# A change to a kernel

A Trainium2 kernel in raw Bass. Each change is traced through the code before it is run; then its result is given, and at the end why.

## The inputs

From the reference program:

~~~python
D_MODEL = 1024
BATCH = 1
SEQ = 256
DEPTH = 2
GRID_W = 64
CTX_LEN = 256
N_MIXERS = 2
N_A_LAYERS = (DEPTH + N_MIXERS - 1) // N_MIXERS
N_B_LAYERS = DEPTH // N_MIXERS
DN_ALPHA = (2.0 * DEPTH) ** 0.25
DN_BETA = (8.0 * DEPTH) ** -0.25
LN_EPS = 1e-5
CHUNK = 128
ROWS_PER_CHUNK = CHUNK // GRID_W
A_WIDTH = D_MODEL
A_HEADS = 8
A_GROUP = A_WIDTH // A_HEADS
GLA_HEADS = 4
GLA_DK = D_MODEL // 2 // GLA_HEADS
GLA_DV = D_MODEL // GLA_HEADS
GLA_QK = GLA_HEADS * GLA_DK
GLA_V = GLA_HEADS * GLA_DV
GLA_GATE_RANK = 16
GLA_TAU = 16.0
GLA_CHUNK = 64
GLA_IN = 2 * GLA_QK + 2 * GLA_V + 2 * GLA_GATE_RANK
PEER_HEADS = 8
PEER_NKEYS = 128
PEER_EXPERTS = PEER_NKEYS * PEER_NKEYS
PEER_QDIM = 128
PEER_HALF = PEER_QDIM // 2
PEER_TOPK = 16
PEER_BLOCK = 128
CHUNK_2 = 64
PE_DIM = 256
EPS = 1e-6
M_HEADS = 4
M_DK = 256
M_DV = 256
M_QK = M_HEADS * M_DK
M_V = M_HEADS * M_DV
CONV_K = 4
R_HEADS = 4
R_DK = 256
R_DV = 512
R_QK = R_HEADS * R_DK
R_V = R_HEADS * R_DV
def setup_inputs(seed=0):
    out = dict(first_inputs(seed))
    for name, value in second_inputs(seed + 1).items():
        if name != "x":
            out[name + "_2"] = value
    return out
def setup_inputs(seed=0):
    import zlib
    import numpy as np
    out = dict(_drawn_inputs(seed))
    spreads = {}
    factors = {'ctx': 3.191,
     'c_ctx': 4.461,
     'b_mod': 3.118,
     'a_norm_g': 8.0,
     'a_norm_b': 8.0,
     'a_b_s': 22.276,
     'b_w_gate': 2.992,
     'b_gate_bias': 8.0,
     'b_gn_g': 36.356,
     'conv_b_2': 8.0,
     'm_norm_g_2': 3.063,
     'r_norm_g_2': 2.778,
     'b_ff2_2': 3.299,
     'norm3_g_2': 14.737}
    for name, (base, spread) in spreads.items():
        noise = np.random.default_rng([zlib.crc32(name.encode()), seed]).standard_normal(out[name].shape)
        drawn = base * np.exp(spread * noise) if base else spread * noise
        out[name] = __import__('jax').numpy.asarray(drawn.astype(out[name].dtype))
    for name, factor in factors.items():
        out[name] = (out[name] * factor).astype(out[name].dtype)
    return out
~~~

## The kernel

This version passes the check below. Parts that the changes do not touch are left out, as marked.

~~~python
from collections import namedtuple
from math import prod
from contextlib import ExitStack, contextmanager
import numpy as np
import concourse.bass as bass
from concourse import mybir
F32 = mybir.dt.float32
F32R = mybir.dt.float32r
U32 = mybir.dt.uint32
I32 = mybir.dt.int32
ALU = mybir.AluOpType
ACT = mybir.ActivationFunctionType
AX_X = mybir.AxisListType.X
P = 128
D = 1024
DB = D // P
SEQ = 256
DEPTH = 2
# ... lines 19 to 21 left out
NC = 512
PAIR = 2
A_HEADS = 8
GLA_HEADS, GLA_DK, GLA_DV, GLA_RANK, GLA_TAU, GLA_CHUNK = 4, 128, 256, 16, 16.0, 64
GLA_QK = GLA_HEADS * GLA_DK
# ... lines 27 to 29 left out
ROW_RING, DIAG_RING = 8, 8
# ... lines 31 to 41 left out
        self.engine, self.sem, self.n = engine, sem, 0
# ... lines 43 to 62 left out
        self.high, self.low = high, low
    def part(self, *index):
        return Split(self.high[index], self.low[index])
# ... lines 66 to 81 left out
def overlay(k, *plans):
    made = []
    for plan in plans[:-1]:
        with buffers(k, **plan) as of:
            made.append(of)
    with buffers(k, **plans[-1]) as of:
        yield (*made, of)
# ... lines 89 to 102 left out
def condition(k, sem, buf):
# ... lines 104 to 109 left out
    cond_landed, acted_set, bias_landed, m_clear, sums_clear, chunk_used, taken, rows_stored = [
# ... lines 111 to 175 left out
def first_mix(k, sem, x, h, buf, given_landed, conditioned):
    H, K = PEER_HEADS, PEER_KEYS
    nc, given = k.nc, k.given
    V, S = nc.vector, nc.scalar
    LANDING, SPLITS = 4, 5
# ... lines 181 to 190 left out
    chunk_high, chunk_low, chunk_used = [sem(n) for n in ("mix_high", "mix_low", "mix_used")]
    h1_set, turned, turn_high, turn_low, acted, taken, q_taken = [
        sem(n) for n in ("h1_set", "mix_turned", "mix_turn_high", "mix_turn_low", "acted", "mix_taken", "q_taken")]
    spread_set, root_set, v_set, spatial_done, y_set, h2_set = [
        sem(n) for n in ("mix_spread", "mix_root", "v_set", "spatial_done", "mix_y_set", "h2_set")]
    scored, copied, x_normed = sem("scored"), [sem("scores_copied0"), sem("scores_copied1")], sem("x_normed")
# ... lines 197 to 256 left out
        for j, part in enumerate((4, 3)):
# ... lines 258 to 310 left out
    def pe_scores(pe, s):
        for n in range(8):
# ... lines 313 to 325 left out
            mm.then_inc(scored, 1)
# ... lines 327 to 333 left out
    def pe_passes(pe, s):
        for p in range(BLOCKS):
# ... lines 336 to 341 left out
            if p == 0:
                pe.wait_ge(turn_low, 12 * s + 4)
            if p in (32, 36):
                pe.wait_ge(turn_low, 12 * s + 6 + (p - 32) // 2)
            if p == 48:
                pe.wait_ge(turn_low, 12 * s + 12)
# ... lines 348 to 362 left out
            mm.then_inc(chunk_used, 1)
# ... lines 364 to 379 left out
    def act_turns(act, s):
        for j, t, half, at in turn_slots():
            yield at + 2
            act.wait_ge(turned, 12 * s + j + 1)
            S.copy(span_of(hT.high, t, half), turned_view(j)).then_inc(turn_high, 1)
    def act_high(act, s):
        for p in range(BLOCKS):
            n = s * BLOCKS + p
            yield max(0, SLOTS[p] - 9)
            act.wait_ge(chunk_landed[n % LANDING], 16 * (n // LANDING + 1))
            if n >= SPLITS:
                act.wait_ge(chunk_used, n + 1 - SPLITS)
            S.copy(weights.high[:, n % SPLITS], landing[:, n % LANDING]).then_inc(chunk_high, 1)
    def act_gelus(act, s):
        for g in range(4):
            yield SLOTS[DB * g + 7] + 2
            act.wait_ge(chunk_used, group_end(s, g))
# ... lines 397 to 408 left out
    def act_queries(act, s):
        for g in (6, 7):
            yield SLOTS[DB * g + 7] + 2
            act.wait_ge(chunk_used, group_end(s, g))
# ... lines 413 to 416 left out
    def score_copies(engine, copy, s, mine):
        for n in range(mine, 8, 2):
            g, t, pair = n // 4, n // 2 % 2, n % 2
            yield score_slot(s, n) + 2
            engine.wait_ge(scored, 8 * s + n + 1)
            first = ((2 * s + t) * H + 4 * g + 2 * pair) * 2 * K
            copy(scores[:, first:first + 4 * K], k.psum[:, 6 + n % 2, :]).then_inc(copied[mine], 1)
# ... lines 424 to 433 left out
    def dve_turns(dve, s):
        for j, t, half, at in turn_slots():
            yield at + 3
            dve.wait_ge(turn_high, 12 * s + j + 1)
            V.tensor_tensor(span_of(hT.low, t, half), turned_view(j), span_of(hT.high, t, half).bitcast(F32), ALU.subtract)\
                .then_inc(turn_low, 1)
# ... lines 440 to 479 left out
    def dve_gates(dve, s):
        for n, (t, half, at) in enumerate(SPATIAL):
# ... lines 482 to 488 left out
            last.then_inc(y_set, 1)
# ... lines 490 to 501 left out
    def dve_out(dve, step, s):
        for g in (4, 5):
            span = slice((g - 4) * NC, (g - 3) * NC)
            for t in range(2):
# ... lines 506 to 508 left out
                dve.wait_ge(chunk_used, group_end(s, g))
# ... lines 510 to 553 left out
    def wait_done(engine):
        engine.wait_ge(chunk_used, 2 * BLOCKS)
        engine.wait_ge(scored, 16)
        engine.wait_ge(x_normed, 4)
    def wait_banks_free(engine):
        for n in range(2):
            engine.wait_ge(copied[n], 8)
# ... lines 561 to 565 left out
def second_mix(k, sem, x, h, buf, before, chosen):
    H, DV, QK, K = GLA_HEADS, GLA_DV, GLA_QK, PEER_KEYS
    nc, given = k.nc, k.given
    V, S = nc.vector, nc.scalar
    w_in, w_out, w_q = given["b_w_in"][0], given["b_w_out"][0], given["p_w_q"][1]
    LAT_LANDING, LAT_SPLITS = 3, 3
# ... lines 572 to 581 stand in the diff
    chunk_landed = [sem(f"gla_landed{n}") for n in range(3)]
    g2_landed, m_rows_landed = [[sem(f"{name}{s}") for s in range(2)] for name in ("g2_landed", "gla_m_rows_landed")]
    n_rows_landed, masks_landed, wg_landed, w2_landed, late_landed, g1_landed, keys_landed = [
# ... lines 585 to 587 left out
    chunk_high, chunk_low, chunk_used, lat_taken, pass_done = [
        sem(n) for n in ("gla_high", "gla_low", "gla_used", "lat_taken", "gla_pass_done")]
    spread_set, root_set, h1_set, turned, turn_high, turn_low, act_taken, dve_taken = [
# ... lines 591 to 595 left out
    ctx_sums, ctx_exp, ctx_keys, state_sums, state_set, decay_sums, decay_set, far_set = [
        sem(n) for n in ("ctx_sums", "ctx_exp", "ctx_keys", "state_sums", "state_set", "decay_sums", "decay_set", "far_set")]
    unit_sums, unit_exp, unit_keys, unit_turned, q_copied, k_copied, unit_scores, att_set, updates, stepped, o_done, o_set = [
        sem(n) for n in ("unit_sums", "unit_exp", "unit_keys", "unit_turned", "q_copied", "k_copied", "unit_scores",
                         "att_set", "unit_updates", "stepped", "o_done", "o_set")]
    y_set, y_inverse_set, y_scaled, h2_set, q_rows_set, q_turned, q_taken, scored = [
        sem(n) for n in ("gla_y_set", "y_inverse_set", "y_scaled", "gla_h2_set", "q_rows_set", "q_turned", "gla_q_taken",
                         "gla_scored")]
    copied = sem("gla_copied")
# ... lines 605 to 608 left out
    ctxT, landing, slots, ctx_kk, ctx_e, ctx_g, ctx_state, ctx_wg, ctx_wg_split, ctx_low, ctx_w2, ctx_masks = (
        buf.ctxT, buf.landing, buf.slots, buf.ctx_kk, buf.ctx_e, buf.ctx_g, buf.ctx_state, buf.ctx_wg, buf.ctx_wg_split,
        buf.ctx_low, buf.ctx_w2, buf.ctx_masks)
    lat_rows, ctx_rows, n_rows, late, g1_row, q_rows, peer_q, scores, keys, spare = (
# ... lines 613 to 616 left out
    after, before_, every = [ctx_masks[:, n, :] for n in range(3)]
# ... lines 618 to 628 left out
    def wait_pass(engine, p):
        of = PASSES[p][0]
        if p == LAST[of]:
            engine.wait_ge(chunk_used, LAT_BLOCKS + 4 * (of + 1))
        else:
            engine.wait_ge(pass_done, sum(1 for n in range(p + 1) if n not in LAST))
# ... lines 635 to 644 left out
    def pool(pool):
        pool.wait_ge(chosen.rows_used, chosen.rows)
# ... lines 647 to 656 left out
    def sync(sp):
        before.wait_tokens_free(sp)
        sp.dma_start(lat_rows[:, 0, :], row(0, 0, 5)).then_inc(g2_landed[0], 16)
        for j, part in enumerate((1, 0)):
# ... lines 661 to 666 left out
        for j, part in enumerate((1, 0)):
# ... lines 668 to 683 left out
        for n in range(COUNT):
            matrix, first = GROUPS[n // 4]
            if n >= LANDING:
                sp.wait_ge(chunk_low, LAT_BLOCKS + n + 1 - LANDING)
            sp.dma_start(landing[:, n % LANDING, :, :],
                         matrix[n % 4 * PAIR * P:(n % 4 + 1) * PAIR * P, first:first + NC]
                         .rearrange("(b p) n -> p b n", p=P)).then_inc(chunk_landed[n % LANDING], 16)
# ... lines 691 to 693 left out
            if n == 5:
                sp.wait_ge(chosen.rows_used, chosen.rows)
                for i, name in enumerate(("gla_after", "gla_before", "gla_every")):
                    sp.dma_start(ctx_masks[:, i, :], given[name]).then_inc(masks_landed, 16)
            if n == 6:
                sp.wait_ge(h1_set, 4)
                for j, part in enumerate((4, 3)):
                    sp.dma_start(late[:, j, :], row(1, 0, part)).then_inc(late_landed, 16)
                for j, name in enumerate(("ln_g", "ln_b")):
                    sp.dma_start(late[:, 2 + j, :], given[name][1, 0].partition_broadcast(P)).then_inc(late_landed, 16)
# ... lines 704 to 708 left out
        sp.wait_ge(chunk_low, LAT_BLOCKS + COUNT)
    def turn_tile(pe, source, t, first):
        for quad in range(2):
            j = first + quad
            if j == 0:
                before.wait_banks_free(pe)
            if j >= 2:
                pe.wait_ge(turn_low, j - 1)
            for b in range(4):
                mine = source[:, t, (4 * quad + b) * P:(4 * quad + b + 1) * P]
                to = k.psum[:, turned_bank(j), b * P:(b + 1) * P]
                mm = nc.tensor.transpose(to, mine, k.ident[:, :])
            mm.then_inc(turned, 1)
    def gates_low(pe, tokens, split, bank, n):
        pe.wait_ge(wg_low, n + 1)
        pe.wait_ge(turn_low, 4 + 4 * n)
# ... lines 725 to 759 left out
    def pe_lat_passes(pe):
        for p in range(LAT_BLOCKS):
# ... lines 762 to 773 left out
            mm.then_inc(chunk_used, 1)
    def pe_units(pe):
        for u, (d, t) in enumerate(UNITS):
# ... lines 777 to 825 left out
            mm.then_inc(o_done, 1)
    def pe_context(pe):
# ... lines 828 to 830 left out
        turn_tile(pe, h, 2, 4)
    def tensor_beside(pe):
        return [Aside(work(pe)) for work in (pe_latent, pe_lat_passes, pe_units, pe_context)]
    def tensor(pe):
        def one_pass(p, pairs=range(4)):
            of, t = PASSES[p]
            tokens = ctxT if t >= 2 else latT_late
            bank = p % 2
            for pair in pairs:
                n = 4 * of + pair
                pe.wait_ge(chunk_low, LAT_BLOCKS + n + 1)
# ... lines 842 to 848 stand in the diff
            if pairs[-1] == 3 and p != LAST[of]:
                mm.then_inc(pass_done, 1)
# ... lines 851 to 859 stand in the diff
        pe.wait_ge(low_set, 4)
        gates_z(2, ctx_low, ctx_w2, (3, 4))
        gates_z(3, ctx_low, ctx_w2, (5, 6))
        for p in (2, 3, 4):
            pe.wait_ge(act_taken, p - 1)
            one_pass(p)
# ... lines 866 to 868 left out
        matmul(k, k.psum[:, 2, :], every, ctx_g_of(0, 3), False, True).then_inc(ctx_sums, 1)
        matmul(k, k.psum[:, 3, :], after, ctx_g_of(0, 3), True, True).then_inc(ctx_sums, 1)
        matmul(k, k.psum[:, 4, :], before_, ctx_g_of(1, 2), True, True).then_inc(ctx_sums, 1)
        matmul(k, k.psum[:, 5, :], before_, ctx_g_of(1, 3), True, False)
        matmul(k, k.psum[:, 5, :], every, ctx_g_of(1, 2), False, True).then_inc(ctx_sums, 1)
        pe.wait_ge(act_taken, 4)
        one_pass(5)
        for d in range(2):
            pe.wait_ge(ctx_keys, 2 * d + 2)
# ... lines 878 to 883 left out
        for d in range(2):
            pe.wait_ge(state_set, d + 1)
            for t in (1, 0):
                for a in range(H):
                    mm = nc.tensor.matmul(k.psum[:, 2 * (1 - t) + a // 2, a % 2 * DV:(a % 2 + 1) * DV],
                                          far[:, d, t, a, :], ctx_state[:, d, a * DV:(a + 1) * DV],
# ... lines 890 to 903 stand in the diff
                pe.wait_ge(q_taken, i - 1)
            for a in range(4):
# ... lines 906 to 912 stand in the diff
            for pair in range(2):
                if i:
                    pe.wait_ge(copied, 2 * i + pair - 1)
                for a in range(2):
                    mm = matmul(k, k.psum[:, 4 + pair, a * 2 * K:(a + 1) * 2 * K],
                                peer_q[:, 4 * (of - 5) + 2 * pair + a, t * P:(t + 1) * P], keys[:, :], True, True)
                mm.then_inc(scored, 1)
# ... lines 920 to 945 stand in the diff
            S.copy(scores[:, first:first + 4 * K], k.psum[:, 4 + pair, :]).then_inc(copied, 1)
    def turned_view(j):
        return k.psum[:, turned_bank(j), :].rearrange("p (b t) -> p b t", b=4)
    def act_turn(act, j, to, t):
        act.wait_ge(turned, j + 1)
        S.copy(tile_of(to.high, t, j), turned_view(j)).then_inc(turn_high, 1)
# ... lines 952 to 954 left out
    def act_wg(act, wg, split, n):
        act.wait_ge(wg_landed, 32 * (n + 1))
        S.copy(split.high[:, :, :], wg[:, :, :]).then_inc(wg_high, 1)
    def act_low(act, low, bank, n):
        act.wait_ge(ones_set, 1 + n)
        act.wait_ge(low_sums, n + 1)
        for lo in (0, 32):
            S.copy(low[lo:lo + GLA_RANK, :], k.psum[lo:lo + GLA_RANK, bank, 0:SEQ]).then_inc(low_set, 1)
    def act_z(act, g, t, first, banks):
        for j, bank in enumerate(banks):
            act.wait_ge(z_done, first + j + 1)
            S.copy(g[:, t % 2, j * QK:(j + 1) * QK], k.psum[:, bank, :]).then_inc(z_set, 1)
# ... lines 967 to 998 left out
    def act_lat_high(act):
        for p in range(LAT_BLOCKS):
            yield lat_slot(p) - 4
            act.wait_ge(chunk_landed[p % LAT_LANDING], 16 * (p // LAT_LANDING + 1))
            if p >= LAT_SPLITS:
                act.wait_ge(chunk_used, p + 1 - LAT_SPLITS)
            S.copy(lat_weights.high[:, p % LAT_SPLITS], lat_landing[:, p % LAT_LANDING]).then_inc(chunk_high, 1)
    def act_lat_take(act):
        for group in range(len(LAT_GROUPS)):
            yield lat_slot(DB * group + 7) + 2
            act.wait_ge(chunk_used, DB * (group + 1))
# ... lines 1010 to 1020 left out
    def act_units(act):
        for u, (d, t) in enumerate(UNITS):
# ... lines 1023 to 1037 left out
            else:
                act.wait_ge(o_done, u)
            from_ = k.psum[:, 6, :].rearrange("p (a t) -> p a t", a=H)
            for c in range(2):
                lo = c * GLA_CHUNK
                last = S.copy(qT[:, c, :, lo:lo + GLA_CHUNK], from_[:, :, lo:lo + GLA_CHUNK])
# ... lines 1044 to 1052 left out
            if u in (0, 1):
                yield base + 21
                act.wait_ge(o_done, u + 1)
                for half in range(2):
                    last = S.copy(y[:, t, half * NC:(half + 1) * NC], k.psum[:, 2 + half, :])
                last.then_inc(o_set, 1)
    def high(act, n):
# ... lines 1060 to 1068 stand in the diff
                last = S.activation(to[:, b], landing[:, n % LANDING, b], ACT.Copy, scale=gain[:, at:at + 1])
            last.then_inc(chunk_high, 1)
        else:
            S.copy(to[:, :, :], landing[:, n % LANDING]).then_inc(chunk_high, 1)
    def act_context(act):
        yield 503
        for j in (4, 5):
            act_turn(act, j, ctxT, 2)
# ... lines 1077 to 1083 left out
    def scalar(act):
        def take(p):
            of, t = PASSES[p]
            wait_pass(act, p)
            if of == 0:
                S.copy(ctx_kk[:, t - 2, :], k.psum[:, p % 2, :]).then_inc(act_taken, 1)
            else:
                S.copy(v[:, t, (of - 1) * NC:of * NC], k.psum[:, p % 2, :]).then_inc(act_taken, 1)
        def y_root_scale(j):
# ... lines 1093 to 1099 left out
            last.then_inc(y_scaled, 1)
        def last_root(j):
            t = 1 - j
            act.wait_ge(spread_set, 7 + j)
            S.activation(x_root[:, t:t + 1], x_spread[:, t:t + 1], ACT.Sqrt).then_inc(root_set, 1)
        act.wait_ge(chosen.rows_used, chosen.rows)
# ... lines 1106 to 1117 left out
        take(1)
# ... lines 1119 to 1123 left out
        take(2)
        for n in (10, 11):
            high(act, n)
        take(3)
        for n in (12, 13):
            high(act, n)
        take(4)
        for n in range(4):
            act.wait_ge(ctx_sums, n + 1)
            S.activation(ctx_e[:, n, :], k.psum[:, 2 + n, :], ACT.Exp).then_inc(ctx_exp, 1)
        high(act, 14)
        take(5)
        for n in (15, 16, 17):
            high(act, n)
        for d in range(2):
            act.wait_ge(state_sums, d + 1)
# ... lines 1140 to 1183 stand in the diff
        dve.wait_ge(chosen.places_set, 8)
        step.settle()
        gain_rows(step, m_of[s](0), m_of[s](1), n_rows[:, 0, :], n_rows[:, 1, :], spare)
# ... lines 1187 to 1219 left out
    def dve_turn(dve, j, to, t):
        dve.wait_ge(turn_high, j + 1)
        V.tensor_tensor(tile_of(to.low, t, j), turned_view(j), tile_of(to.high, t, j).bitcast(F32), ALU.subtract)\
            .then_inc(turn_low, 1)
# ... lines 1224 to 1303 left out
    def dve_units(dve, step):
        yield UNIT_FIRST - 2
        dve.wait_ge(chunk_used, LAT_BLOCKS)
        V.memset(qT[:, :, :, :], 0.0).then_inc(unit_clear, 1)
        V.memset(att[:, :, :, :], 0.0).then_inc(unit_clear, 1)
        for u, (d, t) in enumerate(UNITS):
# ... lines 1310 to 1326 left out
            if u:
                dve.wait_ge(o_done, u)
# ... lines 1329 to 1331 left out
            for n in range(UPDATES[u][1] - UPDATES[u][0]):
# ... lines 1333 to 1336 left out
                for a in range(H):
                    of, span = k.psum[:, 6 + a // 2, a % 2 * DV:(a % 2 + 1) * DV], slice(a * DV, (a + 1) * DV)
# ... lines 1339 to 1344 left out
            if u in (2, 3):
                yield base + 22
                dve.wait_ge(o_done, u + 1)
# ... lines 1348 to 1350 left out
                    last = V.tensor_tensor(to, to, k.psum[:, 2 + half, :], ALU.add)
                last.then_inc(o_set, 1)
    def low_part(dve, n):
# ... lines 1354 to 1360 stand in the diff
                last = V.scalar_tensor_tensor(to.low[:, b], landing[:, n % LANDING, b], gain[:, at:at + 1],
                                              to.high[:, b].bitcast(F32), ALU.mult, ALU.subtract)
            last.then_inc(chunk_low, 1)
        else:
            V.tensor_tensor(to.low[:, :, :], landing[:, n % LANDING], to.high[:, :, :].bitcast(F32), ALU.subtract)\
                .then_inc(chunk_low, 1)
    def dve_context(dve, step):
# ... lines 1368 to 1372 left out
        for j in (4, 5):
            dve_turn(dve, j, ctxT, 2)
        for n in range(2):
            yield 507 + 3 * n
            low_part(dve, n)
    def vector_beside(dve, step):
        return [Aside(work(dve, step)) for work in (dve_latent, dve_lat_low, dve_units, dve_context)]
    def vector(dve, step, first_pick):
        def context_keys():
            for n in range(4):
# ... lines 1383 to 1385 left out
                V.tensor_tensor(ctx_e[:, n, :], ctx_e[:, n, :], ctx_kk[:, t - 2, :], ALU.mult).then_inc(ctx_keys, 1)
        def out(j):
            t = 1 - j
            dve.wait_ge(o_done, 5 + j)
# ... lines 1390 to 1392 left out
        def read_out(j):
# ... lines 1394 to 1407 left out
            last.then_inc(y_set, 1)
            dve.wait_ge(root_set, 5 + j)
            dve.wait_ge(y_set, j + 1)
            V.reciprocal(y_inverse[:, t, :], y_root[:, t, :]).then_inc(y_inverse_set, 1)
        def take(p):
            of, t = PASSES[p]
            span = slice((of - 3) * NC, (of - 2) * NC)
            part = h[:, 3, p % 2 * NC:(p % 2 + 1) * NC]
            wait_pass(dve, p)
            if p == 6:
# ... lines 1418 to 1424 stand in the diff
        def last_norm(j):
            t = 1 - j
            step.settle()
            step.mark(V.bn_aggr(x_moments[:, t, :], x_stats[:, t, :, :]))
            step.settle()
            V.tensor_scalar(x_spread[:, t:t + 1], x_moments[:, t, 1:2], LN_EPS, None, ALU.add).then_inc(spread_set, 1)
            step.mark(V.scalar_tensor_tensor(h[:, t, :], x[:, t, :], x_moments[:, t, 0:1], late[:, 0, :], ALU.subtract, ALU.mult))
            dve.wait_ge(root_set, 7 + j)
            step.mark(V.reciprocal(x_inverse[:, t:t + 1], x_root[:, t:t + 1]))
            step.settle()
            V.scalar_tensor_tensor(h[:, t, :], h[:, t, :], x_inverse[:, t:t + 1], late[:, 1, :], ALU.mult, ALU.add)\
# ... lines 1436 to 1449 stand in the diff
        magnitudes(dve, ctx_g, ctx_e, 4, (3, 4, 5, 6))
        low_part(dve, 8)
        gate_logs(dve, ctx_g, ctx_e, 4, 4)
        for n in range(9, 14):
            low_part(dve, n)
        context_keys()
        for n in range(14, 17):
            low_part(dve, n)
# ... lines 1458 to 1464 stand in the diff
            dve_turn(dve, j, ctxT, 1)
        out(1)
# ... lines 1467 to 1495 stand in the diff
    def scores_ready(dve, n):
        if n == 31:
# ... lines 1498 to 1500 left out
    def x_norm(step, t):
        step.settle()
        step.mark(V.scalar_tensor_tensor(x[:, t, :], x[:, t, :], x_moments[:, t, 0:1], late[:, 2, :], ALU.subtract, ALU.mult))
        step.settle()
        step.mark(V.scalar_tensor_tensor(x[:, t, :], x[:, t, :], x_inverse[:, t:t + 1], late[:, 3, :], ALU.mult, ALU.add))
    def wait_used(engine):
        engine.wait_ge(chunk_used, LAT_BLOCKS + COUNT)
    def wait_picks_free(engine):
        engine.wait_ge(turned, 12)
# ... lines 1510 to 1517 stand in the diff
    mixed.scores_ready, mixed.x_norm, mixed.wait_used = scores_ready, x_norm, wait_used
    return mixed
# ... lines 1520 to 1524 left out
def experts(k, sem, layer, tiles, h, scores, m):
# ... lines 1526 to 1528 left out
    V, S = k.nc.vector, k.nc.scalar
# ... lines 1530 to 1533 left out
    rows, diag = m.rows, m.diag
# ... lines 1535 to 1540 left out
    e.places_set, e.rows_used, e.summed, e.rows, e.first_tile = places_set, rows_used, summed, k.rows_gathered, first_tile
# ... lines 1542 to 1626 left out
    def whole(picking):
        for _ in picking:
# ... lines 1629 to 1663 left out
    def empty(act, t):
        act.wait_ge(rows_used, first_row + (t + 1) * H * TK)
        S.copy(h[:, tiles[t], :], total_of(t).rearrange("p b n -> p (b n)")).then_inc(summed, 1)
# ... lines 1667 to 1712 left out
LANDING, SPLITS, BIAS_ROWS = 6, 4, 3
# ... lines 1714 to 1717 left out
    for part in PARTS:
# ... lines 1719 to 1737 left out
def load_chunk(k, sp, ahead, n):
    layer, c = n // N_CHUNKS, CHUNKS[n % N_CHUNKS]
    given, part = k.given, c.part
    if part.name in IN_STARTS:
# ... lines 1742 to 1746 left out
    sp.dma_start(ahead.landing[:, n % LANDING, :, :],
                 matrix[c.pair * PAIR * P:(c.pair + 1) * PAIR * P, g * NC:(g + 1) * NC].rearrange("(b p) n -> p b n", p=P))\
      .then_inc(ahead.chunk_landed[n % LANDING], 16)
# ... lines 1750 to 1753 left out
def second_block(k, x, out, ahead):
    H = HEADS
    nc, given = k.nc, k.given
    V, S = nc.vector, nc.scalar
    at = IN_AT
    END = DEPTH * N_CHUNKS
    with ExitStack() as ctx:
        def sem(name):
            return ctx.enter_context(nc.semaphore(name))
# ... lines 1763 to 1768 left out
        chunk_high, chunk_low, chunk_used = sem("chunk_high"), sem("chunk_low"), sem("chunk_used")
        dve_step = sem("dve_step")
        spread_set, root_set, x_inverse_set, norm_rows, turned, turn_high, turn_low = [
# ... lines 1772 to 1778 left out
        head_scores, logs_set, probs_set, head_weighed, head_sums, den_set, y_set = [
# ... lines 1780 to 1790 left out
        pair, turned_rows, gates_in = [P, SPLITS, PAIR, NC], [P, DB, SEQ], [P, DEPTH, DB, GATE_ROWS]
# ... lines 1792 to 1818 left out
        (rows, li, fg, spare), (w_pe, pT), rv = share(
            dict(rows=[P, 4, P + SEQ], li=[P, SEQ], fg=[P, SEQ], spare=[P, SEQ]), dict(w_pe=[P, 2, D], pT=[P, 2, SEQ]),
            dict(rv=[P, 2, 2 * D]))
# ... lines 1822 to 1835 left out
        def _(sp):
# ... lines 1837 to 2025 left out
        def _(pe):
# ... lines 2027 to 2225 left out
        def _(act):
            asides = [Aside(work(act)) for work in (act_tail, act_rows, act_biases, act_conv, act_gates, act_heads, act_retention, act_splits_r)]
            def high(n):
                act.wait_ge(chunk_landed[n % LANDING], 16 * (n // LANDING + 1))
                if n >= SPLITS:
                    act.wait_ge(chunk_used, n + 1 - SPLITS)
                S.copy(weights.high[:, n % SPLITS], landing[:, n % LANDING]).then_inc(chunk_high, 1)
# ... lines 2233 to 2411 left out
        def dve_heads(dve, step):
            for layer in range(DEPTH):
                for a in range(H + 1):
# ... lines 2415 to 2439 left out
                    if a >= 1:
                        yield base + 2
                        dve.wait_ge(y_set, layer * H + of + 1)
# ... lines 2443 to 2587 left out
        def _(dve):
# ... lines 2589 to 2593 left out
            for n in range(END + 4):
                if FIRST <= n < END:
                    dve_low(dve, n)
                if n in ENDS and ENDS[n][1].part.name != "ff1":
                    layer, c = ENDS[n]
                    dve.wait_ge(chunk_used, n - c.part.lag + 1)
# ... lines 2600 to 2602 left out
def first_block(k, x, h, ahead):
    TK, K, H = PEER_TOPK, PEER_KEYS, PEER_HEADS
    nc, given = k.nc, k.given
    V, S = nc.vector, nc.scalar
    def gap(units):
        return [P, int(units * D)]
    with cleared(k) as (ctx, sem):
        m0, m1, m2, m3, m4 = Kit(), Kit(), Kit(), Kit(), Kit()
        mod = dict(gap=gap(2), landing=[P, 6, 4 * NC], m=[P, DEPTH * 3, NC], cond=[P, DB, 2], acted=[P, DB, 2])
        mix1 = dict(gap1=gap(18), u=[P, 2, D], v_rows=[P, 2, D], landing=[P, 4, NC], weights_high=([P, 5, NC], F32R),
                    weights_low=([P, 5, NC], F32R), n_rows=[P, 2, D], g_row=[P, D], ws=[P, A_HEADS, P], keys=[P, 2 * K],
                    gap2=gap(0.75), scores=[P, 8 * D])
        mix1_turned = dict(gap=gap(38), hT_high=([P, DB, SEQ], F32R), hT_low=([P, DB, SEQ], F32R))
# ... lines 2616 to 2620 left out
        experts0 = dict(**picks, gap1=[P, 88], rows=[P, ROW_RING, 2 * D], gap2=gap(24), diag=[P, DIAG_RING, P])
        latent = dict(gap1=gap(18), latT_high=([P, DB, SEQ], F32R), latT_low=([P, DB, SEQ], F32R), lat_landing=[P, 3, NC],
                      lat_high=([P, 3, NC], F32R), lat_low=([P, 3, NC], F32R), gap2=gap(0.5), r=[P, 2, D], gap3=gap(5),
                      kk=[P, 2, NC], q=[P, 2, NC], g=[P, 2, 2 * GLA_QK])
        gates = dict(gap=gap(34), e=[P, 2, NC], wg=[P, DB, 64], w2=[P, GLA_QK], wg_high=([P, DB, 64], F32R),
                     wg_low=([P, DB, 64], F32R))
        gates_low = dict(gap=gap(35), low=[P, SEQ])
        units = dict(gap1=gap(18), unit_e=[P, 3, GLA_QK], kT=[P, GLA_HEADS, P], qT=[P, 2, GLA_HEADS, P],
                     att=[P, 2, GLA_HEADS, P], far=[P, 2, 2, GLA_HEADS, P], state=[P, 2, D], gap2=gap(0.5), masks=[P, 4, P],
                     gap3=gap(11), y=[P, 2, D])
        rows = dict(gap=gap(26), lat_rows=[P, 3, D], ctx_rows=[P, 3, D], n_rows=[P, 2, D])
        late = dict(gap=gap(29), late=[P, 4, D], g1_row=[P, D])
        pair = [P, PAIR, NC]
        context = dict(ctx_masks=[P, 3, P], gap1=[P, 640], ctx_low=[P, SEQ], gap2=[P, 768], ctx_e=[P, 4, GLA_QK],
                       ctx_g=[P, 2, 2 * GLA_QK], ctx_state=[P, 2, D], ctx_kk=[P, 2, NC], gap5=gap(1),
                       high4=(pair, F32R), low4=(pair, F32R), high5=(pair, F32R), low5=(pair, F32R), high2=(pair, F32R),
                       low2=(pair, F32R), high3=(pair, F32R), low3=(pair, F32R), ctxT_high=([P, DB, SEQ], F32R),
                       ctxT_low=([P, DB, SEQ], F32R), gap3=gap(2), high0=(pair, F32R), low0=(pair, F32R),
                       ctx_wg_high=([P, DB, 64], F32R), ctx_wg_low=([P, DB, 64], F32R), gap4=gap(7), landing=[P, 3, PAIR, NC],
# ... lines 2640 to 2651 stand in the diff
        _, m3.rows, _, m3.diag = of_experts0[len(picks):]
        m4.rows = m3.rows
        _, lat_high, lat_low, m2.lat_landing, high, low, _, m2.r, _, m2.kk, m2.q, m2.g = of_latent
        m2.latT, m2.lat_weights = Split(lat_high, lat_low), Split(high, low)
        _, m2.e, m2.wg, m2.w2, high, low = of_gates
        m2.wg_split = Split(high, low)
        m2.spare = m2.e[:, :, :].rearrange("p j n -> p (j n)")
        _, m2.unit_e, m2.kT, m2.qT, m2.att, m2.far, m2.state, _, m2.masks, _, m2.y = of_units
        (m2.ctx_masks, _, m2.ctx_low, _, m2.ctx_e, m2.ctx_g, m2.ctx_state, m2.ctx_kk, _, high4, low4, high5, low5, high2,
# ... lines 2661 to 2667 stand in the diff
        m1.hold = m2.hold = hold
        sem_step = sem("first_step")
        constants_landed, tokens_landed = sem("constants_landed"), [sem("x_landed"), sem("ctx_landed")]
        given_landed = Kit()
        def wait_constants(engine):
            engine.wait_ge(constants_landed, 32)
        def wait_tokens(engine, s):
            engine.wait_ge(tokens_landed[s], 16)
# ... lines 2676 to 2680 left out
        chosen2 = experts(k, sem, 1, LAST_TILES, h, m2.scores, m4)
        tail_landed, tail_spread, tail_root, tail_set = [sem(n) for n in ("tail_landed", "tail_spread", "tail_root", "tail_set")]
        stats, moments, spread, root, inverse = mixed1.small
        block = ctx.enter_context(nc.Block())
        def tail_sums(dve, step, n):
# ... lines 2686 to 2689 left out
            step.mark(V.tensor_tensor(h[:, t, :], h[:, t, :], tail_rows[:, 0, :], ALU.mult))
# ... lines 2691 to 2729 left out
        def _(pool):
            conditioned.pool(pool)
            mixed1.pool(pool)
            chosen1.pool(pool, lambda engine: None, wait_rows_free)
            mixed2.pool(pool)
            chosen2.pool(pool, mixed2.wait_picks_free, mixed2.wait_row_free)
        def load_tokens(sp):
# ... lines 2737 to 2739 left out
            sp.dma_start(x[:, 2:4, :], given["ctx"].rearrange("o (t p) d -> p (o t) d", p=P)).then_inc(tokens_landed[1], 16)
        @block.sync
        def _(sp):
# ... lines 2743 to 2745 left out
            sp.dma_start(tail_rows[:, 0, :], k.modulation[0, bass.ds(11 * D, D)].partition_broadcast(P)).then_inc(tail_landed, 16)
            for j, name in enumerate(("ln_g", "ln_b")):
                sp.dma_start(tail_rows[:, 1 + j, :], given[name][1, 1].partition_broadcast(P)).then_inc(tail_landed, 16)
# ... lines 2749 to 2756 left out
        def _(pe):
# ... lines 2758 to 2762 left out
        def _(act):
# ... lines 2764 to 2776 left out
        def _(dve):
# ... lines 2778 to 2793 left out
def program(nc, given, out):
    with ExitStack() as ctx:
        k = Kit()
        k.nc, k.given, k.made = nc, given, 0
        def sem(name):
            return ctx.enter_context(nc.semaphore(name))
        k.row_landed = [sem(f"row_landed{n}") for n in range(ROW_RING)]
        k.rows_gathered, k.chosen = 0, {}
        k.psum = ctx.enter_context(nc.psum_tensor("psum", [P, 8, NC], F32))
        k.modulation = nc.dram_tensor("modulation", (2, DEPTH * 6 * D), F32).ap()
        with buffers(k, ident=[P, P], ones=[P, P], x=[P, 4, D]) as (k.ident, k.ones, x):
            ahead = Kit()
            ahead.small_landed = sem("small_landed")
            ahead.chunk_landed = [sem(f"chunk_landed{n}") for n in range(LANDING)]
# ... lines 2808 to 2844 left out
def kernel(**inputs):
# ... lines 2846 to 2854 left out
    gates = np.zeros((DEPTH, P, 2), np.float32)
# ... lines 2856 to 2859 left out
        gates], axis=2)
# ... lines 2861 to 2874 left out
~~~

## The check

Each version is built for the chip and then run in the instruction-level simulator with its race detector on. The run must end, and the outputs must be finite and agree with the reference within bounds. A version can fail by a data race, a semaphore race, a deadlock, NaN or inf, wrong values, a read of memory that it has not written, or a refusal by the build. The simulator fills memory that was never written with NaN and refuses most reads of bytes that still belong to an earlier tile.

## Change 1, to the kernel above

~~~diff
--- before.py
+++ after.py
@@ -572,10 +572,13 @@
     LAT_GROUPS = [(w_in, NC), (w_in, 2 * NC), (w_in, 3 * NC), (w_in, 0), (w_in, 4 * NC), (w_in, 5 * NC)]
     LAT_BLOCKS = DB * len(LAT_GROUPS)
     LAT_FIRST, UNIT_FIRST, UNIT_SLOTS = 280, 384, 28
-    LANDING, SPLITS = 3, 6
+    LANDING = 3
     GROUPS = [(w_in, NC), (w_in, 2 * NC), (w_in, 3 * NC), (w_out, 0), (w_out, NC), (w_q, 0), (w_q, NC)]
     COUNT = 4 * len(GROUPS)
-    PASSES = [(of, t) for of in range(3) for t in (2, 3)] + [(of, t) for of in range(3, 7) for t in (1, 0)]
+    PASSES = [(of, t) for of in range(3) for t in (2, 3)] + [(3, 1), (4, 1), (3, 0), (5, 1), (4, 0), (5, 0), (6, 1), (6, 0)]
+    SUMS, QUERIES = (6, 7, 8, 10), (9, 11, 12, 13)
+    SLOT_OF = [n % 6 for n in range(12)] + [0, 1, 6, 7, 2, 3, 4, 5] + 2 * [8, 9, 0, 1]
+    SLOT_BEFORE = {n: max(m for m in range(n) if SLOT_OF[m] == SLOT_OF[n]) for n in range(COUNT) if SLOT_OF[n] in SLOT_OF[:n]}
     LAST = [max(p for p, (of, _) in enumerate(PASSES) if of == group) for group in range(len(GROUPS))]
     UNITS = ((0, 0), (0, 1), (1, 1), (1, 0))
     UPDATES = ((0, 2), (2, 3), (3, 5), (5, 6))
@@ -842,7 +845,7 @@
                 for b in range(PAIR):
                     mm = split_matmul(k, k.psum[:, bank, :], tokens.part(slice(None), pair * PAIR + b,
                                                                          slice(t % 2 * P, (t % 2 + 1) * P)),
-                                      slots[n % SPLITS].part(slice(None), b), pair == 0 and b == 0,
+                                      slots[SLOT_OF[n]].part(slice(None), b), pair == 0 and b == 0,
                                       pair == 3 and b == PAIR - 1)
                 if p == LAST[of]:
                     mm.then_inc(chunk_used, 1)
@@ -851,9 +854,10 @@
         latT_late = ctxT
         pe.wait_ge(turn_low, 6)
         pe.wait_ge(o_set, 4)
-        one_pass(0)
+        one_pass(0, (0, 1))
         pe.wait_ge(h1_set, 4)
         turn_tile(pe, h, 3, 6)
+        one_pass(0, (2, 3))
         gates_low(pe, ctxT, ctx_wg_split, 2, 1)
         one_pass(1)
         pe.wait_ge(w2_landed, 128)
@@ -890,14 +894,16 @@
                                           start=d == 0 and a % 2 == 0, stop=d == 1, skip_group_check=True)
                 if d == 1:
                     mm.then_inc(o_done, 1)
-        for t, p in ((1, 6), (0, 7)):
-            pe.wait_ge(y_scaled, p - 5)
-            turn_tile(pe, y, t, 8 + 2 * (p - 6))
-            pe.wait_ge(turn_low, 10 + 2 * (p - 6))
-            one_pass(p)
-        for p in (8, 9):
-            pe.wait_ge(dve_taken, p - 7)
-            one_pass(p)
+        pe.wait_ge(y_scaled, 1)
+        turn_tile(pe, y, 1, 8)
+        pe.wait_ge(turn_low, 10)
+        one_pass(6)
+        pe.wait_ge(y_scaled, 2)
+        turn_tile(pe, y, 0, 10)
+        one_pass(7)
+        pe.wait_ge(turn_low, 12)
+        pe.wait_ge(dve_taken, 1)
+        one_pass(8)
         def turn_queries(i):
             pe.wait_ge(q_rows_set, i + 1)
             if i >= 2:
@@ -906,7 +912,7 @@
                 mm = nc.tensor.transpose(k.psum[:, 2 + i % 2, a * P:(a + 1) * P], q_rows[:, i % 2, a * P:(a + 1) * P], k.ident[:, :])
             mm.then_inc(q_turned, 1)
         def score(i):
-            of, t = PASSES[10 + i]
+            of, t = PASSES[QUERIES[i]]
             if i == 0:
                 pe.wait_ge(keys_landed, 32)
             pe.wait_ge(q_taken, i + 1)
@@ -920,26 +926,29 @@
         pe.wait_ge(h2_set, 1)
         turn_tile(pe, h, 1, 12)
         pe.wait_ge(turn_low, 14)
+        pe.wait_ge(dve_taken, 2)
+        one_pass(9)
         pe.wait_ge(dve_taken, 3)
-        one_pass(10)
+        one_pass(10, (0,))
+        turn_queries(0)
+        one_pass(10, (1,))
+        score(0)
+        one_pass(10, (2, 3))
         pe.wait_ge(h2_set, 2)
         turn_tile(pe, h, 0, 14)
-        turn_queries(0)
-        score(0)
         pe.wait_ge(turn_low, 16)
-        pe.wait_ge(dve_taken, 4)
         one_pass(11)
         turn_queries(1)
+        pe.wait_ge(dve_taken, 4)
         one_pass(12)
         turn_queries(2)
-        score(1)
         one_pass(13)
         turn_queries(3)
-        score(2)
-        score(3)
+        for i in range(1, 4):
+            score(i)
         pe.wait_ge(copied, 8)
     def copy_scores(act, i):
-        of, t = PASSES[10 + i]
+        of, t = PASSES[QUERIES[i]]
         for pair in range(2):
             act.wait_ge(scored, 2 * i + pair + 1)
             first = ((1 - t) * PEER_HEADS + 4 * (of - 5) + 2 * pair) * 2 * K
@@ -1060,9 +1069,17 @@
         if n >= COUNT:
             return
         act.wait_ge(chunk_landed[n % LANDING], 16 * (LAT_BLOCKS // LAT_LANDING + n // LANDING + 1))
-        if n >= SPLITS:
-            act.wait_ge(chunk_used, LAT_BLOCKS + n + 1 - SPLITS)
-        to = slots[n % SPLITS].high
+        if n in SLOT_BEFORE:
+            act.wait_ge(chunk_used, LAT_BLOCKS + SLOT_BEFORE[n] + 1)
+        if SLOT_OF[n] == 6:
+            act.wait_ge(ctx_sums, 4)
+        if SLOT_OF[n] == 7:
+            act.wait_ge(ctx_keys, 4)
+        if SLOT_OF[n] == 8:
+            act.wait_ge(o_done, 6)
+        if SLOT_OF[n] == 9:
+            act.wait_ge(y_set, 2)
+        to = slots[SLOT_OF[n]].high
         if n // 4 in (3, 4):
             for b in range(PAIR):
                 at = n % 4 * PAIR + b
@@ -1140,44 +1157,43 @@
             for half in range(2):
                 last = S.copy(ctx_state[:, d, half * NC:(half + 1) * NC], k.psum[:, 6 - 2 * d + half, :])
             last.then_inc(state_set, 1)
+        for n in (18, 19):
+            high(act, n)
         for j in range(2):
             y_root_scale(j)
             for n in (8 + 2 * j, 9 + 2 * j):
                 act_turn(act, n, ctxT, 1 - j)
-        for n in range(18, 22):
+        for n in range(20, 23):
             high(act, n)
         last_root(0)
-        for n in (22, 23):
-            high(act, n)
+        high(act, 23)
         for j in (12, 13):
             act_turn(act, j, ctxT, 1)
-        last_root(1)
-        for n in (24, 25):
-            high(act, n)
         def take_rows(i):
-            wait_pass(act, 10 + i)
-            S.copy(q_rows[:, i % 2, :], k.psum[:, i % 2, :]).then_inc(q_rows_set, 1)
+            p = QUERIES[i]
+            wait_pass(act, p)
+            S.copy(q_rows[:, i % 2, :], k.psum[:, p % 2, :]).then_inc(q_rows_set, 1)
         def take_queries(i):
-            of, t = PASSES[10 + i]
+            of, t = PASSES[QUERIES[i]]
             act.wait_ge(q_turned, i + 1)
             S.copy(peer_q[:, 4 * (of - 5):4 * (of - 4), t * P:(t + 1) * P],
                    k.psum[:, 2 + i % 2, :].rearrange("p (m t) -> p m t", m=4)).then_inc(q_taken, 1)
         take_rows(0)
         take_queries(0)
+        copy_scores(act, 0)
+        last_root(1)
         for j in (14, 15):
             act_turn(act, j, ctxT, 0)
-        copy_scores(act, 0)
+        for n in range(24, 28):
+            high(act, n)
         take_rows(1)
-        for n in (26, 27):
-            high(act, n)
         take_queries(1)
         take_rows(2)
         take_queries(2)
-        copy_scores(act, 1)
         take_rows(3)
         take_queries(3)
-        copy_scores(act, 2)
-        copy_scores(act, 3)
+        for i in range(1, 4):
+            copy_scores(act, i)
     def gains(dve, step, s):
         dve.wait_ge(m_rows_landed[s], 32)
         dve.wait_ge(n_rows_landed, 32)
@@ -1354,7 +1370,7 @@
         if n >= COUNT:
             return
         dve.wait_ge(chunk_high, LAT_BLOCKS + n + 1)
-        to = slots[n % SPLITS]
+        to = slots[SLOT_OF[n]]
         if n // 4 in (3, 4):
             for b in range(PAIR):
                 at = n % 4 * PAIR + b
@@ -1418,7 +1434,7 @@
                 dve.wait_ge(g1_landed, 16)
             step.settle()
             V.tensor_tensor(part, k.psum[:, p % 2, :], g1_row[:, span], ALU.mult).then_inc(dve_taken, 1)
-            dve.wait_ge(dve_taken, p - 5)
+            dve.wait_ge(dve_taken, SUMS.index(p) + 1)
             step.mark(V.scalar_tensor_tensor(x[:, t, span], x[:, t, span], DN_ALPHA, part, ALU.mult, ALU.add))
             step.settle()
             step.mark(V.bn_stats(x_stats[:, t, of - 3, :], x[:, t, span]))
@@ -1436,14 +1452,14 @@
                 .then_inc(h2_set, 1)
         for _ in sums(dve, step, 3):
             pass
-        low_part(dve, 2)
-        low_part(dve, 3)
         for _ in first_norm(dve, step, 3):
             pass
-        low_part(dve, 4)
+        low_part(dve, 2)
         for j in (6, 7):
             dve_turn(dve, j, ctxT, 3)
+        low_part(dve, 3)
         dve_wg(dve, ctx_wg, ctx_wg_split, 1)
+        low_part(dve, 4)
         for n in range(5, 8):
             low_part(dve, n)
         dve.wait_ge(h1_set, 4)
@@ -1458,7 +1474,8 @@
         dve.wait_ge(late_landed, 64)
         step.settle()
         gain_rows(step, late[:, 0, :], late[:, 1, :], late[:, 2, :], late[:, 3, :], h[:, 0, :])
-        low_part(dve, 17)
+        for n in range(17, 20):
+            low_part(dve, n)
         out(0)
         read_out(0)
         for j in (8, 9):
@@ -1467,29 +1484,25 @@
         read_out(1)
         for j in (10, 11):
             dve_turn(dve, j, ctxT, 0)
-        low_part(dve, 18)
-        take(6)
-        low_part(dve, 19)
-        take(7)
         low_part(dve, 20)
         low_part(dve, 21)
-        take(8)
+        take(6)
+        take(7)
         last_norm(0)
         low_part(dve, 22)
         for j in (12, 13):
             dve_turn(dve, j, ctxT, 1)
         low_part(dve, 23)
-        take(9)
-        last_norm(1)
-        low_part(dve, 24)
-        low_part(dve, 25)
-        for j in (14, 15):
-            dve_turn(dve, j, ctxT, 0)
+        take(8)
         dve.wait_ge(turned, 12)
         dve.wait_ge(copied, 1)
         first_pick(0)
-        low_part(dve, 26)
-        low_part(dve, 27)
+        take(10)
+        last_norm(1)
+        for j in (14, 15):
+            dve_turn(dve, j, ctxT, 0)
+        for n in range(24, 28):
+            low_part(dve, n)
         first_pick(1)
         dve.wait_ge(copied, 2)
         dve.wait_ge(h2_set, 2)
@@ -1510,8 +1523,8 @@
     def wait_row_free(engine, n):
         if n == 0:
             engine.wait_ge(turned, 12)
-        if n >= 4:
-            engine.wait_ge(chunk_used, LAT_BLOCKS + (23, 24, 27, 28)[n - 4])
+        if n in (1, 3, 4, 5, 6, 7):
+            engine.wait_ge(chunk_used, LAT_BLOCKS + {1: 15, 3: 16, 4: 19, 5: 20, 6: 17, 7: 18}[n])
     mixed.pool, mixed.sync, mixed.tensor, mixed.scalar, mixed.vector = pool, sync, tensor, scalar, vector
     mixed.tensor_beside, mixed.scalar_beside, mixed.vector_beside = tensor_beside, scalar_beside, vector_beside
     mixed.wait_picks_free, mixed.wait_row_free = wait_picks_free, wait_row_free
@@ -2640,12 +2653,14 @@
                        ctx_wg=[P, DB, 64], ctx_w2=[P, GLA_QK], peer_q=[P, PEER_HEADS, SEQ], high1=(pair, F32R),
                        low1=(pair, F32R), keys=[P, 2 * K])
         scored = dict(gap1=gap(26), scores=[P, 4 * D], gap2=gap(7), q_rows=[P, 2, NC])
+        out_slots = dict(gap1=gap(4), high6=(pair, F32R), low6=(pair, F32R), gap2=gap(2), high7=(pair, F32R), low7=(pair, F32R),
+                         gap3=gap(12), high8=(pair, F32R), low8=(pair, F32R), gap4=gap(3), high9=(pair, F32R), low9=(pair, F32R))
         experts1 = dict(gap1=gap(34), tail_rows=[P, 3, D], gap2=gap(4), diag=[P, DIAG_RING, P])
         ((_, m0.landing, m0.m, m0.cond, m0.acted), of_mix1, (_, hT_high, hT_low), of_experts0, of_latent, of_gates, (_, m2.low),
          of_units, (_, m2.lat_rows, m2.ctx_rows, m2.n_rows), (_, m2.late, m2.g1_row), of_context, (_, m2.scores, _, m2.q_rows),
-         (_, tail_rows, _, m4.diag), _) = ctx.enter_context(
-            overlay(k, mod, mix1, mix1_turned, experts0, latent, gates, gates_low, units, rows, late, context, scored, experts1,
-                    dict(whole=gap(43))))
+         (_, high6, low6, _, high7, low7, _, high8, low8, _, high9, low9), (_, tail_rows, _, m4.diag), _) = ctx.enter_context(
+            overlay(k, mod, mix1, mix1_turned, experts0, latent, gates, gates_low, units, rows, late, context, scored, out_slots,
+                    experts1, dict(whole=gap(43))))
         _, m1.u, m1.v_rows, m1.landing, weights_high, weights_low, m1.n_rows, m1.g_row, m1.ws, m1.keys, _, m1.scores = of_mix1
         m1.weights, m1.hT = Split(weights_high, weights_low), Split(hT_high, hT_low)
         m3.picks = m4.picks = of_experts0[0:len(picks)]
@@ -2661,7 +2676,8 @@
          low2, high3, low3, ctx_high, ctx_low, _, high0, low0, wg_high, wg_low, _, m2.landing, m2.ctx_wg, m2.ctx_w2, m2.peer_q,
          high1, low1, m2.keys) = of_context
         m2.slots = [Split(*both) for both in ((high0, low0), (high1, low1), (high2, low2), (high3, low3), (high4, low4),
-                                              (high5, low5))]
+                                              (high5, low5), (high6, low6), (high7, low7), (high8, low8),
+                                              (high9, low9))]
         m2.ctxT, m2.ctx_wg_split = Split(ctx_high, ctx_low), Split(wg_high, wg_low)
         def hold(**shapes):
             return ctx.enter_context(buffers(k, **shapes))
~~~

### Trace

1. Hunks in order.
 - Tables: `PASSES`, new `SUMS`, `QUERIES`, `SLOT_OF`, `SLOT_BEFORE`; `SPLITS` goes.
 - `one_pass`: slot index.
 - PE start: pass 0 split around `turn_tile(pe, h, 3, 6)`.
 - PE output passes 6-8, then 9-13 with `turn_queries` and `score` moved.
 - `score` and `copy_scores`: pass from `QUERIES`.
 - `high`: new slot waits.
 - ACT tail reordered; `q_rows` read from bank `p % 2`.
 - `low_part`: slot index.
 - DVE `take`: count from `SUMS`.
 - DVE start, middle and tail reordered.
 - `wait_row_free`: new counts.
 - Overlay `out_slots` (slots 6-9) and its unpacking.

2. Tables. Passes 6..13 are (3,1),(4,1),(3,0),(5,1),(4,0),(5,0),(6,1),(6,0). `LAST` is [1,3,5,8,10,11,13], so groups retire in rising order and chunk m gives the (m+1)th late `chunk_used`. `SLOT_OF` has 12+8+8 = 28 entries. Chunks 12..19 sit in 0,1,6,7,2,3,4,5; chunks 20..27 in 8,9,0,1,8,9,0,1. `SLOT_BEFORE`: 12→6, 13→7, 16→8, 17→9, 18→10, 19→11, 22→12, 23→13, 24→20, 25→21, 26→22, 27→23; 14, 15, 20, 21 have none. The wait `LAT_BLOCKS + SLOT_BEFORE[n] + 1` is the exact last use.

3. Memory of the new slots, in units of 4 KiB per partition. `out_slots`: slot 6 [4,6), 7 [8,10), 8 [22,24), 9 [27,29). In `context`: masks [0,1), low [1,2), `ctx_e` [2,4), `ctx_g` [4,6), `ctx_state` [6,8), `ctx_kk` [8,9), gap [9,10), slots 4,5,2,3 [10,18), `ctxT` [18,22), gap [22,24), slot 0 [24,26), weights [26,27), gap [27,34), landing [34,37), `peer_q` [38,40), slot 1 [40,42). The total stays 43. Fifteen plans meet fifteen targets, and `out_slots` gives twelve parts to twelve names.

4. Slot 6 lies on `ctx_g`. `act.wait_ge(ctx_sums, 4)` follows the last printed read of it. Slot 7 lies on `ctx_kk`, whose printed reader is `context_keys`; `ctx_keys >= 4` covers it. Does chunk 15 deadlock there? DVE reaches `context_keys` after `low_part(13)`, which needs only highs 12 and 13, both earlier on ACT, and the exponentials precede `high(14)`. No cycle.

5. Slot 8: `units` puts `far` at [22,24). The far matmuls bring `o_done` to 6 after the t = 0 tile at d = 1, and `high` waits `o_done, 6`. Slot 9: `latent` puts `r` at [27,29). The lines reading `r` are left out; `y_set >= 2` closes `read_out`, and the one DVE compute operation printed after it there is a reciprocal of `y_root`.

6. Slot 9 also meets `scores` [26,30). `copy_scores` writes (of,t): (5,1) to [26,27), (6,1) to [27,28), (5,0) to [28,29), (6,0) to [29,30). Could copy 1 overwrite `low9` while chunk 25 is live? Copies 1..3 now come after `take_rows(3)`, whose `wait_pass(act, 13)` needs all 28 chunks used. Copy 0 touches only [26,27). Copy 3 meets `late[:,0]`, last read by `last_norm(1)`, before `h2_set` 2 and hence before pass 11. Closed.

7. Start. PE runs pairs 0,1 of pass 0 on chunks 0,1, lowered by `dve_context`. It then turns tile 3. DVE runs `first_norm(3)`, `low_part(2)`, turns 6,7, `low_part(3)`. Load 5 waits for low 2 and load 6 for low 3. Highs 2..4 need no new low. High 6 waits for pass 1, so it cannot precede the turns in the passing code. ACT's order here is left out; a `high(5)` ahead of the norm's root would close a cycle. Bank 0 holds a partial sum during the transposes; `turned_bank` is left out.

8. Passes 6-8. ACT does 18,19 after the state copies: their waits are chunks 10 and 11, from pass 5, and DVE does lows 17..19 before `out(0)`. No wait points back. Pass 6 uses bank 0, the t = 1 half of the far output, which `out(0)` has read before `y_scaled` 1. Pass 7 uses bank 1 and the t = 1 half of `ctxT`; turning tile 0 writes the other half. Pass 8 waits `dve_taken` 1 for bank 0, and DVE takes 6 after lows 20,21, whose highs need only loads, `o_done` 6 and `y_set` 2. `high(22)` waits for pass 8 pair 0. Both t = 1 sums are taken before `last_norm(0)`; ACT reaches `last_root(0)` after `high(22)`. Closed.

9. Passes 9-13. The h t = 1 turns overwrite that half of `ctxT` after passes 6 and 7, and pass 8 reads t = 0. Pass 9 needs low 23 and `dve_taken` 2 (bank 1). Pass 10, bank 0, waits `dve_taken` 3. Between its pairs come `turn_queries(0)` (bank 2) and `score(0)` (banks 4,5). The Trainium skill says `first_mm` clears bits only over the bank written, so bank 0's sum survives, and the start flag is at pair 0 only.

10. Cycle test on that split. ACT `take_rows(0)` waits for pass 9 (`pass_done` 6: passes 0,2,4,6,7,9). Then come `take_queries(0)`, `copy_scores(0)`, `last_root(1)`. DVE waits `copied` 1, picks, `take(10)` (needs pass 10 whole, which needs `q_rows_set` 1 and `q_taken` 1 from ACT), then `last_norm(1)`. PE waits `h2_set` 2, turns tile 0 after pass 10 has read y's t = 0 half, then pass 11. `high(24)` waits for chunk 20, pass 11 pair 0; pass 11 needs `turn_low` 16, which DVE gives before low 24. No cycle.

11. Banks: pass 11 follows `q_rows_set` 1 (bank 1 read). Pass 12 waits `dve_taken` 4. Pass 13 follows `turn_queries(1)`, hence `q_rows_set` 2. `take_rows(2)` rewrites `q_rows[:,0]` after `q_turned` 1, and `take_rows(3)` rewrites row 1 after `q_turned` 2. Scores 1..3 wait `copied` 2i+pair-1, matching ACT's copies in the same order. `take` 8 and 10 share `part` 0 with 6; each has a `step.settle()` first.

12. Rows. The old counts 23,24,27,28 at rows 4..7 match slots 4,5,2,3 at [10,18), so row n is [2+2n,4+2n). New: row 1 is slot 6 (chunk 14, 15), row 3 slot 7 (16), rows 4,5 chunks 18,19 (19,20), rows 6,7 chunks 16,17 (17,18). All match. `m4.diag` [41,42) is `low1`, now last used by chunk 27 instead of 25, both in pass 13. The diag writers are left out.

13. Weighing. No printed access is unordered, and no printed wait closes a cycle. The residue is ACT's hidden start order, `turned_bank`, the readers of `r` and what `first_pick` touches. The riskiest new access is chunk 25 in slot 9 under `scores`, closed by `copy_scores` 1..3 standing after `take_rows(3)`. The forecast is a pass.

Verdict before the run: it passes the check (chance of passing: 81 in 100).

### Result

The version passed the check.

## Why change 1 passed

A near version failed with a data race:

~~~text
RaceCondition: Single-core race (core 0)
WRITE(scores_127) without proper synchronization with prior op READ(low9_141) which is PE instruction #3278, but this WRITE is only synchronized with PE instructions through #3268.
Prior Instruction I-8065 :  PE Matmult out=[dt.float32@psum_set+512:[[4096, 128], [1, 512]]] in=[dt.float32r@low9_141_set:[[1024, 128], [1, 512]], dt.float32r@ctxT_high_111_set+512:[[2048, 128], [1, 128]]] start_tensor_calc=False stop_tensor_calc=False tile_size=(128, 128) tile_position=(0, 0) 
[cut]
~~~

From that version to this one:

~~~diff
--- before.py
+++ after.py
@@ -943,9 +943,8 @@
         one_pass(12)
         turn_queries(2)
-        score(1)
         one_pass(13)
         turn_queries(3)
-        score(2)
-        score(3)
+        for i in range(1, 4):
+            score(i)
         pe.wait_ge(copied, 8)
     def copy_scores(act, i):
@@ -1192,9 +1191,8 @@
         take_rows(2)
         take_queries(2)
-        copy_scores(act, 1)
         take_rows(3)
         take_queries(3)
-        copy_scores(act, 2)
-        copy_scores(act, 3)
+        for i in range(1, 4):
+            copy_scores(act, i)
     def gains(dve, step, s):
         dve.wait_ge(m_rows_landed[s], 32)
~~~

`low9` is the easiest place to break. In units of 4 KiB per partition, `out_slots` puts `high9` at [27,28) and `low9` at [28,29), under `scores` at [26,30). `copy_scores(act, 1)` is for pass 11, (5,0), and writes [28,29), exactly `low9`. Chunk 25 is in slot 9 and is read last in pass 13.

The near version's message names that pair: a write to `scores` against a matmul reading `low9`. The matmul goes to `psum` offset 512, bank 1, and takes `ctxT_high` at offset 512, block 2 of the t = 0 half. Chunk 21 in pass 11 has the same bank and offset, but copy 1 comes after `take_rows(1)`, which waits for pass 11, so the read is chunk 25 in pass 13. There `score(1)` stood before `one_pass(13)` and `copy_scores(act, 1)` before `take_rows(3)`, so the copy's `scored` wait could be met while pass 13 still had reads to come.

Here every copy from 1 on stands after `take_rows(3)`, whose `wait_pass(act, p)` with p = 13 waits for all 28 late chunks, and `score(1)` itself follows `one_pass(13)`. Copy 2 goes to [27,28), `high9`, under the same cover; copy 0 touches only [26,27). The deciding rule, that a write needs proper synchronization with another engine's last read of those bytes, is the checker's, from the message.

On a chip. No chip run of this version is shown, and a pass in the simulator leaves that open.

The trace in hindsight. Step 6 decided it: it placed all four copies, found slot 9 under `scores`, and closed it by `wait_pass(act, 13)` before copies 1 to 3. The near run confirms that this was the live risk.



Steps 5, 7 and 12 rested partly on left-out lines: the readers of `r`, the opening order on ACT, `turned_bank` and the diag writers. The pass settles those doubts for the simulator only.

To carry over. When a buffer is laid over another and the work is reordered, place each write by its byte range and check that its wait reaches the last read of those bytes. A wait on the write's own producer, as `scored` was here, need not cover a later pass that still reads them.
